# A change to a kernel

A Trainium2 kernel in Tile. Each change is traced through the code before it is run; then its result is given, and at the end why.

## The inputs

From the reference program:

~~~python
D_MODEL = 1024
BATCH = 1
SEQ = 256
DEPTH = 1
MIX_WIDTH = D_MODEL
RWKV_WIDTH = MIX_WIDTH // 2
POOL_WIDTH = MIX_WIDTH - RWKV_WIDTH
HEAD_SIZE = 64
N_HEADS = RWKV_WIDTH // HEAD_SIZE
D_DECAY_LORA = max(32, int(round(1.8 * RWKV_WIDTH ** 0.5 / 32)) * 32)
D_AAA_LORA = max(32, int(round(1.8 * RWKV_WIDTH ** 0.5 / 32)) * 32)
D_GATE_LORA = max(32, int(round(0.6 * RWKV_WIDTH ** 0.8 / 32)) * 32)
POOL_WINDOWS = (2, 4, 8, 16)
N_POOL_GROUPS = len(POOL_WINDOWS)
POOL_GROUP = POOL_WIDTH // N_POOL_GROUPS
D_FF = 256 * ((8 * D_MODEL // 3 + 255) // 256)
SPLIT_SIZES = (RWKV_WIDTH, RWKV_WIDTH, RWKV_WIDTH, D_DECAY_LORA, D_AAA_LORA, D_GATE_LORA, POOL_WIDTH)
RWKV_COLS = sum(SPLIT_SIZES[:6])
IN_COLS = sum(SPLIT_SIZES)
RMS_EPS = 1e-6
GN_EPS = 64e-5
L2_EPS = 1e-12
MIX_WIDTH_2 = D_MODEL
HEAD_DIM = 64
SWA_Q_HEADS = 8
SWA_KV_HEADS = 2
SWA_GROUP = SWA_Q_HEADS // SWA_KV_HEADS
WINDOW = 128
BLOCK = 128
DIFF_HEADS = 4
DIFF_VDIM = 2 * HEAD_DIM
Q_BLOCK = 128
def setup_inputs(seed=0):
    out = dict(first_inputs(seed))
    for name, value in second_inputs(seed + 1).items():
        if name != "x":
            out[name + "_2"] = value
    return out
def setup_inputs(seed=0):
    import zlib
    import numpy as np
    out = dict(_drawn_inputs(seed))
    spreads = {}
    factors = {'w_lora_up': 5.965,
     'a0': 3.165,
     'ln_b': 2.758,
     'g_mix_2': 3.094,
     'sinks_2': 8.0,
     'g_diff_2': 5.406,
     'g_cross_2': 8.0,
     'g_mem_2': 8.0,
     'g_mlp_2': 9.703,
     'g_final_2': 7.953}
    for name, (base, spread) in spreads.items():
        noise = np.random.default_rng([zlib.crc32(name.encode()), seed]).standard_normal(out[name].shape)
        drawn = base * np.exp(spread * noise) if base else spread * noise
        out[name] = __import__('jax').numpy.asarray(drawn.astype(out[name].dtype))
    for name, factor in factors.items():
        out[name] = (out[name] * factor).astype(out[name].dtype)
    return out
~~~

## The kernel

This version passes the check below. Parts that the changes do not touch are left out, as marked.

~~~python
import math
from contextlib import ExitStack
import concourse.bass as bass
import concourse.tile as tile
from concourse import mybir
from concourse._compat import with_exitstack
F32 = mybir.dt.float32
F32R = mybir.dt.float32r
BF16 = mybir.dt.bfloat16
I32 = mybir.dt.int32
AF = mybir.ActivationFunctionType
ALU = mybir.AluOpType
# ... lines 13 to 15 left out
P = 128
S = 256
D = 1024
KC = D // P
FF = 2816
FC = FF // P
FF2 = 4096
FC2 = FF2 // P
NPAIR = 4
CH = 64
NCH = S // CH
KAPPA = math.exp(-0.5)
# ... lines 28 to 33 stand in the diff
_o = 0
for _n in _VEC1024:
    PC[_n] = _o
    _o += 8
for _n in _VEC512:
    PC[_n] = _o
    _o += 4
for _n in ("mu_r", "mu_k", "mu_v"):
    PC[_n] = _o
    _o += 4
for _n, _w in (("mu_wa", 1), ("mu_g", 1), ("g_diff_2", 1), ("lams", 4), ("sinks", 8)):
    PC[_n] = _o
    _o += _w
NPC = _o
# ... lines 48 to 55 left out
for _n, _w in (("bd", 128), ("cen", 128), ("id2", 64), ("ms", 64), ("mi", 64), ("m16", 64), ("m32", 64), ("uu", 256), ("icnt", 64)):
    CR[_n] = (_o, _o + _w)
    _o += _w
NCR = _o
QC = {"wl": (0, 512), "al": (512, 1024), "gl": (1024, 1536), "wp": (1536, 2048)}
NQ = 2048
W_IN_COLS = (
    [(1536, 1600), (1600, 1696)]
    + [(512, 640), (0, 128), (1024, 1152), (640, 768), (128, 256), (1152, 1280)]
    + [(768, 896), (256, 384), (1280, 1408), (896, 1024), (384, 512), (1408, 1536)]
    + [(1696 + 128 * i, 1824 + 128 * i) for i in range(4)]
)
def tiles_of(kc, cols):
    return [(k0, nk, c0, c1) for c0, c1 in cols for k0, nk in kc]
T_FFN_UP = tiles_of([(0, 8)], [(128 * i, 128 * i + 128) for i in range(FC)])
T_FFN_DN = tiles_of([(0, 8), (8, 8), (16, 6)], [(128 * i, 128 * i + 128) for i in range(8)])
T_WIN = tiles_of([(0, 8)], W_IN_COLS)
T_OUT = [(k0, 4, c, c + 256) for k0 in (4, 0) for c in range(0, 1024, 256)]
T_OUT2 = [(k0, 4, c, c + 256) for k0 in (0, 4) for c in range(0, 1024, 256)]
T_IN2 = (
# ... lines 76 to 83 left out
T_UP = tiles_of([(0, 8)], [(128 * i, 128 * i + 128) for i in range(FC2)])
T_DN = tiles_of([(8 * k, 8) for k in range(4)], [(128 * i, 128 * i + 128) for i in range(8)])
class Stream:
    def __init__(self, nc, pools, ap, tiles):
        self.nc, self.pools, self.ap, self.tiles = nc, pools, ap, list(tiles)
        self.at, self.off = 0, 0
    def next(self):
        nc = self.nc
        raw_pool, hi_pool, lo_pool = self.pools
        k0, nk, c0, c1 = self.tiles[self.at]
        self.at += 1
        w = c1 - c0
        n = nk * w
        raw = raw_pool.tile([P, WT], F32, tag="raw", name="raw")
        nc.sync.dma_start(raw[:, :n], self.ap[self.off : self.off + P * n].rearrange("(p n) -> p n", p=P))
        self.off += P * n
        hi = hi_pool.tile([P, WT], F32R, tag="hi", name="hi")
        lo = lo_pool.tile([P, WT], F32R, tag="lo", name="lo")
        nc.scalar.copy(hi[:, :n], raw[:, :n])
        nc.vector.tensor_tensor(lo[:, :n], raw[:, :n], hi[:, :n].bitcast(F32), op=ALU.subtract)
        view = lambda t: t[:, :n].rearrange("p (k c) -> p k c", k=nk)
        return k0, nk, view(hi), view(lo)
# ... lines 106 to 111 stand in the diff
    tmp = ctx.enter_context(tc.tile_pool(name="tmp", bufs=2))
    wraw = ctx.enter_context(tc.tile_pool(name="wraw", bufs=3))
    whi = ctx.enter_context(tc.tile_pool(name="whi", bufs=4))
    wlo = ctx.enter_context(tc.tile_pool(name="wlo", bufs=4))
    ps_mm = ctx.enter_context(tc.tile_pool(name="ps_mm", bufs=4, space=PSUM))
    ps_sm = ctx.enter_context(tc.tile_pool(name="ps_sm", bufs=4, space=PSUM))
    dram = ctx.enter_context(tc.tile_pool(name="dram", bufs=1, space=DRAM))
    wpools = (wraw, whi, wlo)
    def bank(pool=None, name="bank"):
        pool = pool or ps_sm
        return pool.tile([P, 512], F32, tag="b", name=name)
    def mmbank():
        return bank(ps_mm, "mmb")
    par = cons.tile([P, NPC], F32, name="par")
# ... lines 126 to 130 left out
    def pv(name, j=0, w=1):
        return par[:, PC[name] + j : PC[name] + j + w]
# ... lines 133 to 143 left out
    def lookup(name, *args, **kw):
        if table["set"] != name:
            load = A.preload_act_table_set(name).ins
            for u in table["users"]:
                tc.add_manual_dep(load, u.name, NOSYNC, reason="table set")
            table.update(set=name, load=load, users=[])
        ins = A.activation(*args, **kw).ins
        tc.add_manual_dep(ins, table["load"].name, NOSYNC, reason="table set")
        table["users"].append(ins)
    LNEXP = "natural_log_exp_and_others"
    SIGTANH = "sigmoid_and_others"
    SILU = "silu_and_others"
    def rsqrt(mean, eps, n=S, name="rs", pool=None):
        pool = pool or tmp
        l = tmp.tile([P, n], F32, tag="rs_l", name="rs_l", bufs=1)
        y = tmp.tile([P, n], F32, tag="rs_y", name="rs_y", bufs=1)
        lookup(LNEXP, l, mean, AF.Ln, bias=EPS[eps])
        lookup(LNEXP, y, l, AF.Exp, scale=-0.5)
        t = tmp.tile([P, n], F32, tag="rs_t", name="rs_t", bufs=1)
        V.scalar_tensor_tensor(t, mean, float(eps), y, op0=ALU.add, op1=ALU.mult)
        V.tensor_tensor(t, t, y, op=ALU.mult)
        V.tensor_scalar(t, t, -0.5, 1.5, op0=ALU.mult, op1=ALU.add)
        r = pool.tile([P, n], F32, tag=name, name=name, bufs=2 if name == "rs" else 1)
        V.tensor_tensor(r, t, y, op=ALU.mult)
        return r
    def split(dst, j, src, scale=None, eng_hi=None):
        hi, lo = dst[:, j, 0, :], dst[:, j, 1, :]
        if scale is None:
            A.copy(hi, src)
            V.tensor_tensor(lo, src, hi.bitcast(F32), op=ALU.subtract)
        else:
            A.mul(hi, src, scale)
            V.scalar_tensor_tensor(lo, src, scale, hi.bitcast(F32), op0=ALU.mult, op1=ALU.subtract)
    def new_act(name):
        return act.tile([P, KC, 2, S], F32R, tag="act", name=name)
    class SumSq:
        def __init__(self, n=KC):
            self.acc = tmp.tile([P, S], F32, tag="ss_acc", name="ss_acc")
            self.n, self.at = n, 0
        def add(self, src, scale=None):
            last = self.at == self.n - 1
            if last:
                self.last = tmp.tile([P, S], F32, tag="ss_last", name="ss_last", bufs=1)
                if scale is None:
                    A.activation(self.last, src, AF.Square)
                else:
                    A.activation(self.last, src, AF.Square, scale=scale)
            else:
                dst = self.acc
                if self.at:
                    dst = tmp.tile([P, S], F32, tag="ss_sq", name="ss_sq")
                if scale is None:
                    G.tensor_tensor(dst, src, src, op=ALU.mult)
                else:
                    t = tmp.tile([P, S], F32, tag="ss_t", name="ss_t", bufs=1)
                    G.tensor_scalar(t, src, scale, None, op0=ALU.mult)
                    G.tensor_tensor(dst, t, t, op=ALU.mult)
                if self.at:
                    G.tensor_tensor(self.acc, self.acc, dst, op=ALU.add)
            self.at += 1
        def mean(self):
            b = bank()
            PE.matmul(b[:, :S], lhsT=cgv("ones"), rhs=self.acc, start=True, stop=False)
            PE.matmul(b[:, :S], lhsT=cgv("ones"), rhs=self.last, start=False, stop=True)
            return b[:, :S]
    def mm3(dst, hi, lo, x, k, first, last):
        xh, xl = x[:, k, 0, :], x[:, k, 1, :]
# ... lines 211 to 220 stand in the diff
        if xnew is not None:
            split(xnew, j, xj, gain)
        for s, g in ss:
            s.add(xj, g)
    xa = new_act("xa")
    sq0 = act.tile([P, KC, S], F32, tag="act", name="sq0")
    for j in range(KC):
        split(xa, j, xT[:, j, :], pv("ffn1_norm", j))
        G.tensor_tensor(sq0[:, j, :], xT[:, j, :], xT[:, j, :], op=ALU.mult)
# ... lines 230 to 234 left out
    def swiglu(x, norm, n_gate, n_up, n_dn, xnew, gain, ss, mid=None):
# ... lines 236 to 238 left out
        with tc.tile_pool(name="h", bufs=1) as hp, tc.tile_pool(name="ht", bufs=2) as ht:
            h = hp.tile([P, FC, 2, S], F32R, name="h")
            for f in range(FC):
# ... lines 242 to 245 left out
                if f == 0:
                    rstd = norm()
# ... lines 248 to 258 left out
            for j in range(KC):
                b = mmbank()
                for _ in range(3):
                    k0, nk, hi, lo = sd.next()
                    for k in range(nk):
                        mm3(b[:, :S], hi[:, k, :], lo[:, k, :], h, k0 + k, k0 + k == 0, k0 + k == FC - 1)
                residual(j, b[:, :S], 0.5, gain(j), xnew, [(s, g(j) if g else None) for s, g in ss])
    one1 = cons.tile([1, 1], F32, name="one1")
    G.memset(one1, 1.0)
    def per_token(rs, name):
        b = bank()
        for t in range(2):
            PE.matmul(b[:, t : t + 1], lhsT=rs[0:1, t * P : (t + 1) * P], rhs=one1, start=True, stop=True)
# ... lines 272 to 278 stand in the diff
                dst = banks[t]
                for k in range(nk):
                    xh, xl = (x[:, k0 + k, s, t * P : (t + 1) * P] for s in (0, 1))
                    f, l = k0 + k == 0, k0 + k == KC - 1
# ... lines 283 to 288 stand in the diff
        nonlocal mg
        mg = new_act("mg")
        with tc.tile_pool(name="memp", bufs=2) as mp:
            for j in range(KC):
                mt = mp.tile([P, S], F32, name="memT")
# ... lines 294 to 310 stand in the diff
    y = None
    xc = None
    kv_ctx = ExitStack()
    with ExitStack() as rs_ctx:
        rk = rs_ctx.enter_context(tc.tile_pool(name="rk", bufs=1))
        early = ExitStack()
        re_ = early.enter_context(tc.tile_pool(name="re", bufs=1))
        rt = early.enter_context(tc.tile_pool(name="rt", bufs=16))
        def big(name, pool=None):
            return (pool or rk).tile([P, NPAIR, S], F32, name=name)
        def t256(name, w=S):
            return rt.tile([P, w], F32, tag="t", name=name)
# ... lines 323 to 326 left out
        def crv(name):
            return cr[:, CR[name][0] : CR[name][1]]
        def qv(name):
            return qm[:, QC[name][0] : QC[name][1]]
        def hmm(dst, lhsT, rhs, first=True, last=True):
            for h in range(2):
                sl = slice(h * 64, h * 64 + 64)
                PE.matmul(dst[sl], lhsT=lhsT[sl], rhs=rhs[sl], start=first, stop=last, skip_group_check=True)
        st = Stream(nc, wpools, a["win"], T_WIN)
        def shift(ps, np_, mu, dst):
            p = t256("sh_p", S + 1)
            G.memset(p[:np_, 0:1], 0.0)
            V.tensor_tensor(p[:np_, 1:], ps, rstd[:np_], op=ALU.mult)
# ... lines 340 to 390 stand in the diff
            Di, Dv, De = t256("Di"), t256("Dv"), t256("De")
            v2 = lambda x: x.rearrange("p (t s) -> p t s", t=2)
            dm = t256("dm", NCH)
            lookup(LNEXP, v2(Di), cum[:, :, 0, :], AF.Exp, scale=-KAPPA)
            lookup(LNEXP, v2(Dv), cum[:, :, 0, :], AF.Exp, scale=KAPPA)
            lookup(LNEXP, v2(De), cum[:, :, 1, :], AF.Exp, scale=-KAPPA)
            lookup(
                LNEXP,
                dm.rearrange("p (t c) -> p t c", t=2),
                cum[:, :, 1, :].rearrange("p t (c s) -> p t c s", c=2)[:, :, :, 0],
                AF.Exp,
# ... lines 402 to 433 stand in the diff
                bvw = b.rearrange("p (c e t) -> p c e t", c=NCH, e=2)
                for c in range(NCH):
                    hmm(bvw[:, c], lhs[:, p, c * CH : (c + 1) * CH], aqc[:, :, c, :])
            for b, dA, dM in ((bb, AbT, MbT), (bk2, AkT, MkT)):
# ... lines 438 to 478 stand in the diff
        def rows(d, h):
            return d[:, h, 0 : CH * CH].rearrange("u (s t) -> s u t", t=CH)
        def blocks(d):
            fl = d.rearrange("u h n -> (u h n)")
            return bass.AP(fl.tensor, fl.offset, [[HS // 4, P], [CH, 16], [1, 16]])
        def units(tl):
            return tl.rearrange("p a (c t) -> p (a c) t", t=CH)
# ... lines 486 to 509 left out
        for i, src in enumerate((TU, GU)):
            dZ = dram.tile([NU, 2, HS], F32, name=f"dZ{i}")
            for h in range(2):
                G.dma_start(rows(dZ, h), zt[:64, None, 0:CH].to_broadcast((64, NU, CH)))
            A.dma_start(blocks(dZ), src)
            t_ = tgg[:, i]
            for h in range(2):
                A.dma_start(units(t_[h * 64 : (h + 1) * 64]), rows(dZ, h))
            TG.append(t_)
# ... lines 519 to 643 stand in the diff
    def rope_tables():
      with tc.tile_pool(name="rope", bufs=1) as rp:
        posi = rp.tile([P, S], I32, name="posi")
        A.dma_start(posi, a["pos"].partition_broadcast(P))
        ang = rp.tile([P, S], F32, name="ang")
        G.tensor_copy(ang, posi)
        G.tensor_scalar(ang, ang, cgv("invf"), None, op0=ALU.mult)
        n = rp.tile([P, S], F32, name="n")
        MAGIC = 12582912.0
        G.tensor_scalar(n, ang, 1.0 / (2 * PI), None, op0=ALU.mult)
        G.tensor_scalar(n, n, MAGIC, None, op0=ALU.add)
        G.tensor_scalar(n, n, MAGIC, None, op0=ALU.subtract)
# ... lines 656 to 668 left out
        G.tensor_tensor(ang, ang, t, op=ALU.add)
# ... lines 670 to 672 left out
    ss, ssg = SumSq(), SumSq()
# ... lines 674 to 678 left out
    with ExitStack() as at_ctx:
        ak = at_ctx.enter_context(tc.tile_pool(name="ak", bufs=1))
        at = at_ctx.enter_context(tc.tile_pool(name="at", bufs=2))
# ... lines 682 to 698 left out
        o2 = new_act("o2")
        st = Stream(nc, wpools, a["win2"], T_IN2)
        def rope(b, pool, name, bufs=None):
            t1 = at.tile([P, S], F32, tag="ro1", name="ro1")
# ... lines 703 to 720 left out
        V.tensor_tensor(mean2, ssg.mean(), r1, op=ALU.mult)
        V.tensor_tensor(mean2, mean2, r1, op=ALU.mult)
        r2 = rsqrt(mean2, 1e-5, name="rs_2", pool=ak)
        rho = ak.tile([P, S], F32, name="rho")
        V.tensor_tensor(rho, r1, r2, op=ALU.mult)
# ... lines 726 to 728 left out
        V.tensor_tensor(crs, cosT, rho, op=ALU.mult)
        srs = ak.tile([P, S], F32, name="srs")
        V.tensor_tensor(srs, sinT, rho, op=ALU.mult)
# ... lines 732 to 735 left out
        for c in range(2):
            bs = [mmbank(), mmbank()]
# ... lines 738 to 753 left out
        def exps(bs, negm):
            e = at.tile([P, 2, 384], F32, tag="e", name="e")
            den = at.tile([P, 2, 2], F32, tag="den", name="den")
            for h in range(2):
                for bl_ in range(2):
                    lookup(
                        LNEXP, e[:, h, BLK[bl_]], bs[h][:, BLK[bl_]], AF.Exp,
                        bias=negm[:, h, bl_ : bl_ + 1], scale=0.125, accum_out=den[:, h, bl_ : bl_ + 1],
# ... lines 762 to 771 left out
        def swa(g, q):
            bs = [scores(q, kaM, h, 0) for h in range(2)]
# ... lines 774 to 795 left out
        def diff(h, q, kM):
            bs = [scores(q, kM, c, 1) for c in range(2)]
# ... lines 798 to 817 left out
            b2 = bank()
            PE.matmul(b2[:, :S], lhsT=cgv("ones128"), rhs=sq, start=True, stop=True)
            rd = rsqrt(b2[:, :S], 1e-5)
            on = at.tile([P, S], F32, tag="on", name="on")
            V.scalar_tensor_tensor(on, bO[:, :S], gd, rd, op0=ALU.mult, op1=ALU.mult)
            split(o2, 4 + h, on)
        for g in range(4):
            if g < 3:
                b = mmbank()
                proj_tile(st, xd, b[:, :S])
                qa.append(rope(b, at, "qr", 3))
            swa(g, qa[g])
        for h in range(4):
            b = mmbank()
            proj_tile(st, xd, b[:, :S])
            kM = masked(rope(b, at, "kr"), "kdM", 2)
            b = mmbank()
            proj_tile(st, xd, b[:, :S])
# ... lines 836 to 842 stand in the diff
            qc = at.tile([P, 2, S], F32, tag="qc", name="qc")
            bq = [mmbank(), mmbank()]
            for i in range(2):
                proj_tile(st, xe, bq[i][:, :S])
            if h == 0:
                rstd = rsqrt(ss.mean(), 1e-5)
            for i in range(2):
                V.tensor_tensor(qc[:, i, :], bq[i][:, :S], rstd, op=ALU.mult)
            bS_ = bank()
# ... lines 852 to 874 left out
            for i in range(2):
                for mt in range(2):
                    PE.matmul(
                        bO[:, i * S : (i + 1) * S],
                        lhsT=Vm[:, mt, h * 256 + i * P : h * 256 + (i + 1) * P],
                        rhs=pT[:, mt, :],
                        start=mt == 0,
                        stop=mt == 1,
                    )
            for i in range(2):
# ... lines 885 to 891 stand in the diff
        st = Stream(nc, wpools, a["up"], T_UP)
        sd = Stream(nc, wpools, a["dn"], T_DN)
        ahead = []
        for f_ in range(2):
            ahead.append(mmbank())
            proj_tile(st, xf, ahead[f_][:, :S])
        rstd = rsqrt(ss.mean(), 1e-5)
# ... lines 899 to 910 left out
        ss = SumSq()
        for j in range(KC):
            b = mmbank()
            for _ in range(4):
                k0, nk, hi, lo = sd.next()
# ... lines 916 to 921 left out
        rstd = rsqrt(ss.mean(), 1e-5)
        for j in range(KC):
            (G if j in (1, 4, 6) else V).tensor_tensor(og[:, 1, j, :], og[:, 0, j, :], rstd, op=ALU.mult)
            if j in (3, 5, 7):
                js = slice({3: 0, 5: 4, 7: 6}[j], j + 1)
# ... lines 927 to 951 left out
    same = (p[:, None] // 64) == (p[None, :] // 64)
# ... lines 953 to 964 left out
    put(cr, CR, "icnt", np.tile(cnt.reshape(1, 64), (P, 1)))
    return cg, cb, cr
def _layout(i):
# ... lines 968 to 971 left out
    par = np.zeros((P, NPC), f)
# ... lines 973 to 1008 left out
    def pair(o1, o2):
# ... lines 1010 to 1044 left out
~~~

## The check

Each version is built for the chip and then run in the instruction-level simulator with its race detector on. The run must end, and the outputs must be finite and agree with the reference within bounds. A version can fail by a data race, a semaphore race, a deadlock, NaN or inf, wrong values, a read of memory that it has not written, or a refusal by the build. The simulator fills memory that was never written with NaN and refuses most reads of bytes that still belong to an earlier tile. Tile gives a tile its slot at its first write; tiles of one tag take their slots in the order in which the code first writes them, while other ready work may be reordered; a deadlock over slots is found when the kernel is built.

## Change 1, to the kernel above

~~~diff
--- before.py
+++ after.py
@@ -28,6 +28,7 @@
 LAM_INIT = 0.8 - 0.6 * math.exp(-0.3 * 0)
 PI = math.pi
 WT = 1024
+FILL = (64, 2, 4, 2, 1, 2, 3, 2, 2)
 _VEC1024 = ["ffn1_norm", "mix_norm", "ffn2_norm", "final_norm", "g_mix_2", "g_cross_2", "g_mem_2", "g_mlp_2", "g_final_2"]
 _VEC512 = ["a0", "k_k", "k_a", "r_k", "ln_w", "ln_b", "pool_scale"]
 PC = {}
@@ -106,6 +107,7 @@
 @with_exitstack
 def tile_kernel(ctx: ExitStack, tc: tile.TileContext, a, out: bass.AP, dump=None):
     nc = tc.nc
+    ctx.enter_context(tc.manual_schedule(engines={mybir.EngineType.PE}))
     V, A, G, PE = nc.vector, nc.scalar, nc.gpsimd, nc.tensor
     cons = ctx.enter_context(tc.tile_pool(name="cons", bufs=1))
     act = ctx.enter_context(tc.tile_pool(name="act", bufs=3))
@@ -211,10 +213,26 @@
         PE.matmul(dst, lhsT=hi, rhs=xh, start=first, stop=False, skip_group_check=True)
         PE.matmul(dst, lhsT=hi, rhs=xl, start=False, stop=False, skip_group_check=True)
         PE.matmul(dst, lhsT=lo, rhs=xh, start=False, stop=last, skip_group_check=True)
-    def proj_tile(st, x, dst, m=P):
+    def g_proj(st, x, dst, m=P):
         k0, nk, hi, lo = st.next()
         for k in range(nk):
             mm3(dst, hi[:, k, :m], lo[:, k, :m], x, k0 + k, k0 + k == 0, k0 + k == KC - 1)
+            yield
+    def proj_tile(st, x, dst, m=P):
+        for _ in g_proj(st, x, dst, m):
+            pass
+    class Filler:
+        def __init__(self, *gens):
+            self.gens = list(gens)
+        def __call__(self, n):
+            while n > 0 and self.gens:
+                try:
+                    next(self.gens[0])
+                    n -= 1
+                except StopIteration:
+                    self.gens.pop(0)
+        def drain(self):
+            self(1 << 30)
     def residual(j, ps, scale, gain, xnew, ss, ssgain=None):
         xj = xT[:, j, :]
         V.scalar_tensor_tensor(xj, ps, float(scale), xj, op0=ALU.mult, op1=ALU.add)
@@ -272,7 +290,7 @@
         r = tmp.tile([P, 2], F32, tag=name, name=name, bufs=1)
         V.tensor_copy(r, b[:, :2])
         return r
-    def proj_n(st, x, banks, ntile):
+    def g_proj_n(st, x, banks, ntile):
         for i in range(ntile):
             k0, nk, hi, lo = st.next()
             for t in range(2):
@@ -283,6 +301,10 @@
                     PE.matmul(dst, lhsT=xh, rhs=hi[:, k, :], start=f, stop=False, skip_group_check=True)
                     PE.matmul(dst, lhsT=xl, rhs=hi[:, k, :], start=False, stop=False, skip_group_check=True)
                     PE.matmul(dst, lhsT=xh, rhs=lo[:, k, :], start=False, stop=l, skip_group_check=True)
+                    yield
+    def proj_n(st, x, banks, ntile):
+        for _ in g_proj_n(st, x, banks, ntile):
+            pass
     mg = None
     memss = SumSq()
     def memory_operand():
@@ -294,17 +316,35 @@
                 A.dma_start(mt, a["mem"][:, j, :])
                 split(mg, j, mt, pv("g_mem_2", j))
                 memss.add(mt)
-    def memory_kv(rm, rmN, KmT, Vm):
+    def g_memory_kv(rm, rmN, KmT, Vm):
         st = Stream(nc, wpools, a["ckv"], T_CKV)
         for j in range(KC):
             b = mmbank()
-            proj_tile(st, mg, b[:, :S])
+            yield from g_proj(st, mg, b[:, :S])
             V.tensor_tensor(KmT[:, j, :], b[:, :S], rm, op=ALU.mult)
         for j in range(4):
             bs = [mmbank(), mmbank()]
-            proj_n(st, mg, [b[:, :S] for b in bs], 2)
+            yield from g_proj_n(st, mg, [b[:, :S] for b in bs], 2)
             for t in range(2):
                 A.mul(Vm[:, t, j * 256 : (j + 1) * 256], bs[t][:, :S], rmN[:, t : t + 1])
+    def g_out_first(st, src, banks):
+        for q in range(4):
+            k0, nk, hi, lo = st.next()
+            for jj in range(2):
+                for k in range(nk):
+                    js = slice(jj * P, (jj + 1) * P)
+                    mm3(banks[q][:, jj * S : (jj + 1) * S], hi[:, k, js], lo[:, k, js], src, k0 + k, jj == 0 and k == 0, False)
+                    yield
+    def out_second(st, src, banks, scale, gain, xnew, ss):
+        for q in range(4):
+            k0, nk, hi, lo = st.next()
+            for jj in range(2):
+                for k in range(nk):
+                    js = slice(jj * P, (jj + 1) * P)
+                    mm3(banks[q][:, jj * S : (jj + 1) * S], hi[:, k, js], lo[:, k, js], src, k0 + k, False, k == nk - 1)
+            for jj in range(2):
+                j = 2 * q + jj
+                residual(j, banks[q][:, jj * S : (jj + 1) * S], scale, gain(j), xnew, [(s, None) for s in ss])
     xb = new_act("xb")
     ss = SumSq()
     swiglu(xa, first_rstd, "g1", "u1", "d1", xb, lambda j: pv("mix_norm", j), [(ss, None)], mid=memory_operand)
@@ -340,51 +380,32 @@
             d = t256("sh_d")
             G.tensor_tensor(d[:np_], p[:np_, :S], p[:np_, 1:], op=ALU.subtract)
             V.scalar_tensor_tensor(dst, d[:np_], mu, p[:np_, 1:], op0=ALU.mult, op1=ALU.add)
-        bwa, bgl = mmbank(), mmbank()
-        proj_tile(st, xb, bwa[:64, :S], 64)
-        proj_tile(st, xb, bgl[:96, :S], 96)
-        rstd = rsqrt(ss.mean(), 1e-6)
-        rm = rsqrt(memss.mean(), 1e-5, name="rs_m", pool=rk)
-        rmN = per_token(rm, "rmN")
-        pwa = re_.tile([P, S], F32, name="pwa")
-        shift(bwa[:64, :S], 64, par[:64, PC["mu_wa"] : PC["mu_wa"] + 1], pwa[:64])
-        pgl = re_.tile([P, S], F32, name="pgl")
-        shift(bgl[:96, :S], 96, par[:96, PC["mu_g"] : PC["mu_g"] + 1], pgl[:96])
-        tw = re_.tile([P, S], F32, name="tw")
-        G.memset(tw[32:33], 1.0)
-        lookup(SIGTANH, tw[:32], pwa[:32], AF.Tanh)
-        sgl = re_.tile([P, S], F32, name="sgl")
-        lookup(SIGTANH, sgl[:96], pgl[:96], AF.Sigmoid)
-        sig = re_.tile([P, 2, 512], F32, name="sig")
-        for t in range(2):
-            bz = bank()
-            PE.matmul(bz, lhsT=tw[:33, t * P : (t + 1) * P], rhs=qv("wl")[:33], start=True, stop=True)
-            lookup(SIGTANH, sig[:, t, :], bz, AF.Sigmoid)
+        def c4(ap):
+            return ap.rearrange("p (c t) -> p c t", c=NCH)
+        def bc(m, n=NCH):
+            return m[:, None, :].to_broadcast((P, n, m.shape[1]))
         aq = [rk.tile([P, 2, S], F32, name=f"aq{p}") for p in range(NPAIR)]
         bh, kh, vT = big("bh", re_), big("kh", re_), big("vT", re_)
         gl, gb = big("gl"), big("gb")
         f = rk.tile([P, NPAIR, NCH], F32, name="f")
         Vn, Bn, Kn = big("Vn"), big("Bn"), big("Kn")
         AbT, AkT, MbT, MkT = big("AbT"), big("AkT"), big("MbT"), big("MkT")
-        for p in range(NPAIR):
+        pwa = re_.tile([P, S], F32, name="pwa")
+        pgl = re_.tile([P, S], F32, name="pgl")
+        tw = re_.tile([P, S], F32, name="tw")
+        G.memset(tw[32:33], 1.0)
+        sgl = re_.tile([P, S], F32, name="sgl")
+        sig = re_.tile([P, 2, 512], F32, name="sig")
+        pair = [{} for _ in range(NPAIR)]
+        def proj_one(nm, p):
+            b = mmbank()
+            proj_tile(st, xb, b[:, :S])
+            dst = vT[:, p, :] if nm == "mu_v" else t256(nm)
+            pair[p][nm] = dst
+            return lambda: shift(b[:, :S], P, pv(nm, p), dst)
+        def cum_part(p):
+            bcum = bank()
             cs = slice(p * P, (p + 1) * P)
-            ba = bank()
-            PE.matmul(ba[:, :S], lhsT=qv("al")[32:64, cs], rhs=pwa[32:64], start=True, stop=True)
-            PE.matmul(ba[:, S:], lhsT=qv("gl")[:96, cs], rhs=sgl[:96], start=True, stop=True)
-            lookup(SIGTANH, bh[:, p, :], ba[:, :S], AF.Sigmoid, bias=pv("a0", p))
-            V.tensor_copy(gl[:, p, :], ba[:, S:])
-        def c4(ap):
-            return ap.rearrange("p (c t) -> p c t", c=NCH)
-        def bc(m, n=NCH):
-            return m[:, None, :].to_broadcast((P, n, m.shape[1]))
-        for p in range(NPAIR):
-            cs = slice(p * P, (p + 1) * P)
-            bk, br, bv = mmbank(), mmbank(), mmbank()
-            kp, rp_, vp = t256("kp"), t256("rp"), vT[:, p, :]
-            for b, nm, dst in ((bk, "mu_k", kp), (br, "mu_r", rp_), (bv, "mu_v", vp)):
-                proj_tile(st, xb, b[:, :S])
-                shift(b[:, :S], P, pv(nm, p), dst)
-            bcum = bank()
             for t in range(2):
                 PE.matmul(bcum[:, t * 256 : (t + 1) * 256], lhsT=sig[:, t, cs], rhs=crv("uu"), start=True, stop=True)
             cum = bcum.rearrange("p (t e s) -> p t e s", t=2, e=2)
@@ -402,32 +423,41 @@
                 scale=KAPPA,
             )
             V.tensor_tensor(f[:, p, 0 : NCH - 1], c4(Di)[:, 0 : NCH - 1, CH - 1], dm[:, 1:NCH], op=ALU.mult)
+            pair[p].update(Di=Di, Dv=Dv, De=De)
+        def key_part(p):
+            q = pair[p]
+            kp = q["mu_k"]
             sq = t256("sq")
             A.activation(sq, kp, AF.Square, scale=pv("k_k", p))
             bs = bank()
+            q["bs"] = bs
             PE.matmul(bs[:, :S], lhsT=crv("bd"), rhs=sq, start=True, stop=True)
             ms = t256("ms")
             V.tensor_scalar(ms, bs[:, :S], 1e-24 / 64, None, op0=ALU.max)
             rn = rsqrt(ms, 0.0)
             kk = t256("kk")
             V.scalar_tensor_tensor(kk, kp, pv("k_k", p), rn, op0=ALU.mult, op1=ALU.mult)
-            V.scalar_tensor_tensor(aq[p][:, 0, :], kk, -0.125, De, op0=ALU.mult, op1=ALU.mult)
-            V.tensor_tensor(aq[p][:, 1, :], rp_, Di, op=ALU.mult)
+            V.scalar_tensor_tensor(aq[p][:, 0, :], kk, -0.125, q["De"], op0=ALU.mult, op1=ALU.mult)
             t1 = t256("t1")
             V.scalar_tensor_tensor(t1, kk, 0.125, bh[:, p, :], op0=ALU.mult, op1=ALU.mult)
             t2 = t256("t2")
             V.tensor_scalar(t2, bh[:, p, :], -1.0, pv("k_a", p), op0=ALU.add, op1=ALU.mult)
-            G.tensor_tensor(bh[:, p, :], t1, Dv, op=ALU.mult)
+            G.tensor_tensor(bh[:, p, :], t1, q["Dv"], op=ALU.mult)
             kf = t256("kf")
             V.scalar_tensor_tensor(kf, t2, 1.0, kp, op0=ALU.add, op1=ALU.mult)
-            G.tensor_tensor(kh[:, p, :], kf, Dv, op=ALU.mult)
+            G.tensor_tensor(kh[:, p, :], kf, q["Dv"], op=ALU.mult)
+            V.tensor_tensor(aq[p][:, 1, :], q["mu_r"], q["Di"], op=ALU.mult)
             t3 = t256("t3")
-            V.scalar_tensor_tensor(t3, rp_, pv("r_k", p), kf, op0=ALU.mult, op1=ALU.mult)
-            PE.matmul(bs[:, S:], lhsT=crv("bd"), rhs=t3, start=True, stop=True)
+            V.scalar_tensor_tensor(t3, q["mu_r"], pv("r_k", p), kf, op0=ALU.mult, op1=ALU.mult)
+            q["t3"] = t3
+        def bonus_part(p):
+            bs = pair[p]["bs"]
+            PE.matmul(bs[:, S:], lhsT=crv("bd"), rhs=pair[p]["t3"], start=True, stop=True)
             t4 = t256("t4")
-            V.scalar_tensor_tensor(t4, bs[:, S:], 64.0, vp, op0=ALU.mult, op1=ALU.mult)
+            V.scalar_tensor_tensor(t4, bs[:, S:], 64.0, vT[:, p, :], op0=ALU.mult, op1=ALU.mult)
             V.scalar_tensor_tensor(gb[:, p, :], t4, pv("ln_b", p), gl[:, p, :], op0=ALU.add, op1=ALU.mult)
             G.tensor_scalar(gl[:, p, :], gl[:, p, :], pv("ln_w", p), None, op0=ALU.mult)
+        def score_part(p):
             bb, bk2 = bank(), bank()
             aqc = aq[p].rearrange("p e (c t) -> p e c t", c=NCH)
             for lhs, b in ((bh, bb), (kh, bk2)):
@@ -438,41 +468,100 @@
                 bvw = b.rearrange("p (c e t) -> p c e t", c=NCH, e=2)
                 V.tensor_tensor(c4(dA[:, p, :]), bvw[:, :, 0, :], bc(crv("ms")), op=ALU.mult)
                 V.tensor_tensor(c4(dM[:, p, :]), bvw[:, :, 1, :], bc(crv("mi")), op=ALU.mult)
+        def form_part(p):
             bn1, bn2 = bank(), bank()
-            for src, b, o in ((bh, bn1, 0), (kh, bn1, S), (vT, bn2, 0)):
+            for src, b, o in ((vT, bn2, 0), (bh, bn1, 0), (kh, bn1, S)):
                 for c in range(NCH):
                     hmm(b[:, o + c * CH : o + (c + 1) * CH], src[:, p, c * CH : (c + 1) * CH], crv("id2"))
+            A.copy(Vn[:, p, :], bn2[:, :S])
             A.copy(Bn[:, p, :], bn1[:, :S])
             A.copy(Kn[:, p, :], bn1[:, S:])
-            A.copy(Vn[:, p, :], bn2[:, :S])
-        y = new_act("y")
-        for g_ in range(4):
-            b = mmbank()
-            proj_tile(st, xb, b[:, :S])
-            win = 2 << g_
-            pp = t256("pp")
-            V.tensor_tensor(pp, b[:, :S], rstd, op=ALU.mult)
-            cur = pp
-            sh = 1
-            while sh < win:
-                nx = t256("pw")
-                G.tensor_copy(nx[:, :sh], cur[:, :sh])
-                G.tensor_tensor(nx[:, sh:], cur[:, sh:], cur[:, : S - sh], op=ALU.add)
-                cur = nx
-                sh *= 2
-            po = t256("po")
-            V.scalar_tensor_tensor(po, cur, 1.0 / win, pp, op0=ALU.mult, op1=ALU.subtract)
-            V.tensor_tensor(po[:, :16], cur[:, :16], crv("icnt")[:, g_ * 16 : (g_ + 1) * 16], op=ALU.mult)
-            V.tensor_tensor(po[:, :16], po[:, :16], pp[:, :16], op=ALU.subtract)
-            bm = bank()
-            PE.matmul(bm[:, :S], lhsT=qv("wp")[:, g_ * P : (g_ + 1) * P], rhs=po, start=True, stop=True)
-            split(y, 4 + g_, bm[:, :S], pv("pool_scale", g_))
+        bwa, bgl = mmbank(), mmbank()
+        proj_tile(st, xb, bwa[:64, :S], 64)
+        proj_tile(st, xb, bgl[:96, :S], 96)
+        rstd = rsqrt(ss.mean(), 1e-6)
+        shift(bwa[:64, :S], 64, par[:64, PC["mu_wa"] : PC["mu_wa"] + 1], pwa[:64])
+        shift(bgl[:96, :S], 96, par[:96, PC["mu_g"] : PC["mu_g"] + 1], pgl[:96])
+        rm = rsqrt(memss.mean(), 1e-5, name="rs_m", pool=rk)
+        lookup(SIGTANH, tw[:32], pwa[:32], AF.Tanh)
+        lookup(SIGTANH, sgl[:96], pgl[:96], AF.Sigmoid)
+        proj_one("mu_k", 0)()
+        proj_one("mu_r", 0)()
+        for t in range(2):
+            bz = bank()
+            PE.matmul(bz, lhsT=tw[:33, t * P : (t + 1) * P], rhs=qv("wl")[:33], start=True, stop=True)
+            lookup(SIGTANH, sig[:, t, :], bz, AF.Sigmoid)
+        for p in range(NPAIR):
+            cs = slice(p * P, (p + 1) * P)
+            ba = bank()
+            PE.matmul(ba[:, :S], lhsT=qv("al")[32:64, cs], rhs=pwa[32:64], start=True, stop=True)
+            PE.matmul(ba[:, S:], lhsT=qv("gl")[:96, cs], rhs=sgl[:96], start=True, stop=True)
+            lookup(SIGTANH, bh[:, p, :], ba[:, :S], AF.Sigmoid, bias=pv("a0", p))
+            V.tensor_copy(gl[:, p, :], ba[:, S:])
+        rmN = per_token(rm, "rmN")
+        proj_one("mu_v", 0)()
+        cum_part(0)
+        for p in range(NPAIR):
+            if p + 1 < NPAIR:
+                proj_one("mu_k", p + 1)()
+                key_part(p)
+                proj_one("mu_r", p + 1)()
+                cum_part(p + 1)
+                proj_one("mu_v", p + 1)()
+                bonus_part(p)
+                score_part(p)
+                form_part(p)
+            else:
+                y = new_act("y")
+                pooled = {}
+                def pool_proj(g_):
+                    b = mmbank()
+                    proj_tile(st, xb, b[:, :S])
+                    win = 2 << g_
+                    pp = t256("pp")
+                    V.tensor_tensor(pp, b[:, :S], rstd, op=ALU.mult)
+                    cur = pp
+                    sh = 1
+                    while sh < win:
+                        nx = t256("pw")
+                        G.tensor_copy(nx[:, :sh], cur[:, :sh])
+                        G.tensor_tensor(nx[:, sh:], cur[:, sh:], cur[:, : S - sh], op=ALU.add)
+                        cur = nx
+                        sh *= 2
+                    po = t256("po")
+                    V.scalar_tensor_tensor(po, cur, 1.0 / win, pp, op0=ALU.mult, op1=ALU.subtract)
+                    V.tensor_tensor(po[:, :16], cur[:, :16], crv("icnt")[:, g_ * 16 : (g_ + 1) * 16], op=ALU.mult)
+                    V.tensor_tensor(po[:, :16], po[:, :16], pp[:, :16], op=ALU.subtract)
+                    pooled[g_] = po
+                def pool_mix(g_):
+                    bm = bank()
+                    PE.matmul(bm[:, :S], lhsT=qv("wp")[:, g_ * P : (g_ + 1) * P], rhs=pooled[g_], start=True, stop=True)
+                    split(y, 4 + g_, bm[:, :S], pv("pool_scale", g_))
+                pool_proj(3)
+                key_part(p)
+                pool_proj(2)
+                pool_proj(1)
+                pool_mix(3)
+                bonus_part(p)
+                score_part(p)
+                pool_proj(0)
+                form_part(p)
+                pool_mix(2)
+                pool_mix(1)
+                pool_mix(0)
         early.close()
         kvp = kv_ctx.enter_context(tc.tile_pool(name="kvp", bufs=1, side="right"))
         KmT = kvp.tile([P, KC, S], F32, name="KmT")
         Vm = kvp.tile([P, 2, D], F32, name="Vm")
+        rl = rs_ctx.enter_context(tc.tile_pool(name="rl", bufs=1))
         rt = rs_ctx.enter_context(tc.tile_pool(name="rt2", bufs=10))
-        r2k = rs_ctx.enter_context(tc.tile_pool(name="r2k", bufs=4))
+        r2k = rs_ctx.enter_context(tc.tile_pool(name="r2k", bufs=6))
+        st_out = Stream(nc, wpools, a["wout"], T_OUT)
+        banks_out = []
+        def g_wout():
+            banks_out.extend(mmbank() for _ in range(4))
+            yield from g_out_first(st_out, y, banks_out)
+        fill = Filler(g_memory_kv(rm, rmN, KmT, Vm), g_wout())
         tgg = act.tile([P, 3, NPAIR, S], F32, tag="act", name="tgg")
         HS = CH * CH + CH
         NU = NPAIR * NCH
@@ -519,125 +608,142 @@
         T16, G16 = TG
         G64 = tgg[:, 2]
         HB = NPAIR * S // 2
-        for q in range(2):
-            ps_ = slice(2 * q, 2 * q + 2)
-            def bank8():
-                b = bank()
-                return b, b.rearrange("p (n t) -> p n t", t=CH)
-            def flat2(tl):
-                return tl.rearrange("p a b -> p (a b)") if len(tl.shape) == 3 else tl
-            def n8(tl):
-                return flat2(tl).rearrange("p (n t) -> p n t", t=CH)
-            Tc, Gc = flat2(T16[:, ps_, :]), flat2(G16[:, ps_, :])
-            Ab2 = flat2(AbT[:, ps_, :])
-            for lv, mname in enumerate(("m16", "m32")):
-                Y_ = r2k.tile([P, HB], F32, tag="t", name="lvY")
-                G.tensor_tensor(n8(Y_), n8(Ab2), bc(crv(mname), 8), op=ALU.mult)
-                b1, b1v = bank8()
-                for n in range(8):
-                    hmm(b1v[:, n], n8(Y_)[:, n], n8(Tc)[:, n])
-                P1 = r2k.tile([P, HB], F32, tag="t", name="lvP")
-                A.copy(P1, b1)
-                b2, b2v = bank8()
-                for n in range(8):
-                    hmm(b2v[:, n], n8(P1)[:, n], n8(Gc)[:, n])
-                if lv == 0:
-                    b3, b3v = bank8()
-                    for n in range(8):
-                        hmm(b3v[:, n], n8(Gc)[:, n], n8(P1)[:, n])
-                    Tn, Gn = r2k.tile([P, HB], F32, tag="t", name="lvT"), r2k.tile([P, HB], F32, tag="t", name="lvG")
-                    V.tensor_tensor(Gn, b2, Gc, op=ALU.add)
-                    V.tensor_tensor(Tn, b3, Tc, op=ALU.add)
-                    Tc, Gc = Tn, Gn
-                else:
-                    V.tensor_tensor(flat2(G64[:, ps_, :]), b2, Gc, op=ALU.add)
+        halves = [slice(0, 2), slice(2, 4)]
+        def flat(tl):
+            return tl.rearrange("p a b -> p (a b)") if len(tl.shape) == 3 else tl
+        def n8(tl):
+            return flat(tl).rearrange("p (n t) -> p n t", t=CH)
+        def products(lhsT, rhs):
+            b = bank()
+            bv = b.rearrange("p (n t) -> p n t", t=CH)
+            for n in range(8):
+                hmm(bv[:, n], n8(lhsT)[:, n], n8(rhs)[:, n])
+            return b
+        def half(name):
+            return r2k.tile([P, HB], F32, tag="t", name=name)
+        Y16 = rl.tile([P, NPAIR, S], F32, name="Y16")
+        for q in halves:
+            G.tensor_tensor(n8(Y16[:, q, :]), n8(AbT[:, q, :]), bc(crv("m16"), 8), op=ALU.mult)
+        for q in halves:
+            G.tensor_tensor(n8(AbT[:, q, :]), n8(AbT[:, q, :]), bc(crv("m32"), 8), op=ALU.mult)
+        fill(FILL[0])
+        P1 = []
+        for q in halves:
+            b = products(Y16[:, q, :], T16[:, q, :])
+            P1.append(half("P1"))
+            A.copy(P1[-1], b)
+        fill(FILL[1])
+        T32, G32 = [], []
+        for i, q in enumerate(halves):
+            b = products(P1[i], G16[:, q, :])
+            G32.append(half("G32"))
+            V.tensor_tensor(G32[i], b, flat(G16[:, q, :]), op=ALU.add)
+            b = products(G16[:, q, :], P1[i])
+            T32.append(half("T32"))
+            V.tensor_tensor(T32[i], b, flat(T16[:, q, :]), op=ALU.add)
+        fill(FILL[2])
+        P2 = []
+        for i, q in enumerate(halves):
+            b = products(AbT[:, q, :], T32[i])
+            P2.append(half("P2"))
+            A.copy(P2[-1], b)
+        fill(FILL[3])
+        for i, q in enumerate(halves):
+            b = products(P2[i], G32[i])
+            V.tensor_tensor(flat(G64[:, q, :]), b, G32[i], op=ALU.add)
+        def half_bank():
+            b = bank()
+            return b, b[:, :S].rearrange("p (n t) -> p n t", t=CH)
+        def t4(name):
+            return t256(name).rearrange("p (n t) -> p n t", t=CH)
+        def norm_one(c, bY):
+            yc = t256("yc")
+            A.copy(yc, bY[:, :S])
+            def centre():
+                b2 = bank()
+                PE.matmul(b2[:, :S], lhsT=crv("cen"), rhs=yc, start=True, stop=True)
+                ysq = t256("ysq")
+                A.activation(ysq, b2[:, :S], AF.Square)
+                def variance():
+                    b3 = bank()
+                    PE.matmul(b3[:, :S], lhsT=crv("bd"), rhs=ysq, start=True, stop=True)
+                    rg = rsqrt(b3[:, :S], 64e-5)
+                    cc = slice(c * CH, (c + 1) * CH)
+                    yn = t256("yn")
+                    V.tensor_tensor(yn, b2[:, :S], rg, op=ALU.mult)
+                    ynv = yn.rearrange("p (n t) -> p n t", t=CH)
+                    V.tensor_tensor(ynv, ynv, gl[:, :, cc], op=ALU.mult)
+                    V.tensor_tensor(ynv, ynv, gb[:, :, cc], op=ALU.add)
+                    A.copy(y[:, 0:4, 0, cc], ynv)
+                    V.tensor_tensor(y[:, 0:4, 1, cc], ynv, y[:, 0:4, 0, cc].bitcast(F32), op=ALU.subtract)
+                return variance
+            return centre
+        def scores_of_values(c):
+            b, bR = half_bank()
+            cc = slice(c * CH, (c + 1) * CH)
+            for p in range(NPAIR):
+                hmm(bR[:, p], AkT[:, p, cc], Vn[:, p, cc], p == 0, c == 0)
+            return bR
+        bR = scores_of_values(0)
         Sst = None
+        centre = None
         for c in range(NCH):
             cc = slice(c * CH, (c + 1) * CH)
-            p4 = lambda b: b[:, :S].rearrange("p (n t) -> p n t", t=CH)
-            b = bank()
-            bR = p4(b)
+            more = c < NCH - 1
+            if Sst is not None:
+                for p in range(NPAIR):
+                    hmm(bR[:, p], aq[p][:, 0, cc], Sst[:, p, :], False, True)
+            R = t4("R")
+            V.tensor_copy(R, bR)
+            bYf, bY = half_bank()
             for p in range(NPAIR):
-                hmm(bR[:, p], AkT[:, p, cc], Vn[:, p, cc], True, Sst is None)
+                hmm(bY[:, p], Vn[:, p, cc], MkT[:, p, cc], p == 0, False)
                 if Sst is not None:
-                    hmm(bR[:, p], aq[p][:, 0, cc], Sst[:, p, :], False, True)
-            R = t256("R").rearrange("p (n t) -> p n t", t=CH)
-            V.tensor_copy(R, bR)
-            b = bank()
-            bSA = p4(b)
+                    hmm(bY[:, p], Sst[:, p, :], aq[p][:, 1, cc], False, False)
+            fill(FILL[4])
+            _, bSA = half_bank()
             for p in range(NPAIR):
                 hmm(bSA[:, p], G64[:, p, cc], R[:, p])
-            SA = t256("SA").rearrange("p (n t) -> p n t", t=CH)
+            SA = t4("SA")
             V.tensor_copy(SA, bSA)
-            Snew = None
-            if c < NCH - 1:
-                b = bank()
-                bS = p4(b)
+            variance = centre() if centre else None
+            if more:
+                fb = f[:, :, c][:, :, None].to_broadcast((P, NPAIR, CH))
+                if Sst is not None:
+                    Sf = t4("Sf")
+                    G.tensor_tensor(Sf, Sst, fb, op=ALU.mult)
+                _, bS = half_bank()
                 for p in range(NPAIR):
-                    hmm(bS[:, p], Kn[:, p, cc], Vn[:, p, cc], True, False)
+                    hmm(bS[:, p], Kn[:, p, cc], Vn[:, p, cc], p == 0, False)
+            fill(FILL[5])
+            if more:
+                for p in range(NPAIR):
                     hmm(bS[:, p], Bn[:, p, cc], SA[:, p], False, True)
-                Snew = t256("Sst").rearrange("p (n t) -> p n t", t=CH)
-                fb = f[:, :, c][:, :, None].to_broadcast((P, NPAIR, CH))
+                Snew = t4("Sst")
                 V.tensor_tensor(Snew, bS, fb, op=ALU.mult)
                 if Sst is not None:
-                    Sf = t256("Sf").rearrange("p (n t) -> p n t", t=CH)
-                    G.tensor_tensor(Sf, Sst, fb, op=ALU.mult)
                     V.tensor_tensor(Snew, Snew, Sf, op=ALU.add)
-            b = bank()
-            bY = p4(b)
             for p in range(NPAIR):
-                hmm(bY[:, p], Vn[:, p, cc], MkT[:, p, cc], True, False)
-                if Sst is not None:
-                    hmm(bY[:, p], Sst[:, p, :], aq[p][:, 1, cc], False, False)
                 hmm(bY[:, p], SA[:, p], MbT[:, p, cc], False, True)
-            Sst = Snew
-            yc = t256("yc")
-            A.copy(yc, b[:, :S])
-            b2 = bank()
-            PE.matmul(b2[:, :S], lhsT=crv("cen"), rhs=yc, start=True, stop=True)
-            ysq = t256("ysq")
-            A.activation(ysq, b2[:, :S], AF.Square)
-            b3 = bank()
-            PE.matmul(b3[:, :S], lhsT=crv("bd"), rhs=ysq, start=True, stop=True)
-            rg = rsqrt(b3[:, :S], 64e-5)
-            yn = t256("yn")
-            V.tensor_tensor(yn, b2[:, :S], rg, op=ALU.mult)
-            ynv = yn.rearrange("p (n t) -> p n t", t=CH)
-            V.tensor_tensor(ynv, ynv, gl[:, :, cc], op=ALU.mult)
-            V.tensor_tensor(ynv, ynv, gb[:, :, cc], op=ALU.add)
-            A.copy(y[:, 0:4, 0, cc], ynv)
-            V.tensor_tensor(y[:, 0:4, 1, cc], ynv, y[:, 0:4, 0, cc].bitcast(F32), op=ALU.subtract)
+            centre = norm_one(c, bYf)
+            if variance:
+                variance()
+            if more:
+                bR = scores_of_values(c + 1)
+                Sst = Snew
+            fill(FILL[6])
+        fill(FILL[7])
+        variance = centre()
+        fill(FILL[8])
+        variance()
+        fill.drain()
         if dump:
             for nm, t_ in (("gl", gl), ("gb", gb), ("AbT", AbT), ("T16", T16), ("G16", G16), ("G64", G64), ("kh", kh), ("bh", bh), ("vT", vT), ("Vn", Vn)):
                 if nm in dump:
                     nc.sync.dma_start(dump[nm], t_)
-        memory_kv(rm, rmN, KmT, Vm)
-    def out_proj(name, tiles, src, scale, gain, xnew, ss):
-        st = Stream(nc, wpools, a[name], tiles)
-        banks = [mmbank() for _ in range(4)]
-        order = []
-        for half in range(2):
-            for q in range(4):
-                k0, nk, hi, lo = st.next()
-                for jj in range(2):
-                    dst = banks[q][:, jj * S : (jj + 1) * S]
-                    for k in range(nk):
-                        mm3(
-                            dst,
-                            hi[:, k, jj * P : (jj + 1) * P],
-                            lo[:, k, jj * P : (jj + 1) * P],
-                            src,
-                            k0 + k,
-                            half == 0 and jj == 0 and k == 0,
-                            half == 1 and k == nk - 1,
-                        )
-                if half == 1:
-                    for jj in range(2):
-                        j = 2 * q + jj
-                        residual(j, banks[q][:, jj * S : (jj + 1) * S], scale, gain(j), xnew, [(s, None) for s in ss])
     xc = new_act("xc")
     ss = SumSq()
-    out_proj("wout", T_OUT, y, 1.0, lambda j: pv("ffn2_norm", j), xc, [ss])
+    out_second(st_out, y, banks_out, 1.0, lambda j: pv("ffn2_norm", j), xc, [ss])
     ssc = ss
     cosT = kvp.tile([P, S], F32, name="cosT")
     sinT = kvp.tile([P, S], F32, name="sinT")
@@ -836,7 +942,10 @@
             diff(h, rope(b, at, "qr", 3), kM)
         xe = new_act("xe")
         ss = SumSq()
-        out_proj("wout2", T_OUT2, o2, 1.0, lambda j: pv("g_cross_2", j), xe, [ss])
+        st = Stream(nc, wpools, a["wout2"], T_OUT2)
+        banks = [mmbank() for _ in range(4)]
+        Filler(g_out_first(st, o2, banks)).drain()
+        out_second(st, o2, banks, 1.0, lambda j: pv("g_cross_2", j), xe, [ss])
         o3 = new_act("o3")
         st = Stream(nc, wpools, a["cq"], T_CQ)
         for h in range(4):
@@ -885,7 +994,10 @@
                 split(o3, 2 * h + i, bO[:, i * S : (i + 1) * S])
         xf = new_act("xf")
         ss = SumSq()
-        out_proj("co", T_OUT2, o3, 1.0, lambda j: pv("g_mlp_2", j), xf, [ss])
+        st = Stream(nc, wpools, a["co"], T_OUT2)
+        banks = [mmbank() for _ in range(4)]
+        Filler(g_out_first(st, o3, banks)).drain()
+        out_second(st, o3, banks, 1.0, lambda j: pv("g_mlp_2", j), xf, [ss])
     kv_ctx.close()
     with tc.tile_pool(name="h2", bufs=1) as hp, tc.tile_pool(name="ht", bufs=2) as ht:
         h = hp.tile([P, FC2, 2, S], F32R, name="h2")
~~~

### Trace

1. The diff, hunk by hunk.
 - `FILL`: nine counts.
 - `tc.manual_schedule(engines={PE})`: TensorE keeps code order.
 - `proj_tile` becomes a wrapper over `g_proj`; `Filler` is new.
 - `proj_n` becomes a wrapper over `g_proj_n`.
 - `memory_kv` becomes a generator; `g_out_first` and `out_second` replace `out_proj`.
 - The projection phase is cut into `proj_one`, `cum_part`, `key_part`, `bonus_part`, `score_part`, `form_part`, `pool_proj`, `pool_mix` (tag `t` with 16 slots, ps_mm and ps_sm 4 banks each, `Stream` over `T_WIN`).
 - New pool `rl`; `r2k` goes from 4 to 6 slots; `fill` is built.
 - The level products and the chunk scan are rewritten (ps_sm banks, tag `t` with 10 slots).
 - `wout`, `wout2` and `co` go through the two new functions.

2. Generators and fill counts. `g_memory_kv` yields 8 x 8 = 64 times in its first loop, if each tile there holds eight K blocks (the `T_CKV` lines are left out). `g_wout` yields 4 x 2 x 4 = 32. The fills ask for 64 + 2 + 4 + 2 + 4 x (1 + 2 + 3) + 2 + 2 = 100, and `fill.drain()` takes the rest, so `KmT`, `Vm` and all of `banks_out` are issued before `out_second`. `banks_out.extend(mmbank() ...)` runs only once the memory generator is exhausted. By then every ps_mm bank it used has its `V.tensor_tensor` or `A.mul` reader in the code, so four banks can be had. This closes.

3. Output projection flags. In bank q the first matmul has `jj == 0 and k == 0`. By the Trainium skill's PSUM page a `first_mm` matmul clears the written-bits of the whole bank over the quadrants it writes, and later matmuls without it overwrite where the bit is clear. So `jj=1` first overwrites columns 256 to 511, then adds. `out_second` passes first=False and adds onto both halves. `T_OUT` has k0=4 first, reading `y[:,4:8]`, and k0=0 last, reading the scan's blocks; `T_OUT2` has 0 then 4. Each first part takes four tiles and each second part four, which is the whole list of eight. This closes.

4. Scan flags. `scores_of_values(c)` starts at p=0 only; p=1 to 3 find clear bits and overwrite; at c>=1 `aq[p][:, 0, cc]` by `Sst` adds. Was the old start on every p needed? No: `hmm` covers both 64-partition halves at p=0, so all four quadrants are cleared. `bY` does p0 start, p0 add, p1 overwrite, p1 add, and after the fill `SA` by `MbT` adds. `bS` is started by `Kn` products and closed by `Bn` by `SA`. No other group starts in those banks in between. At c=0 `Sst` is None, the score group stops at once and `bY` skips the state; at c=3 `more` is false and `Snew` is not read. This closes.

5. Scan slots. In ps_sm at a middle chunk: `bR` frees at the copy to `R`, `bY` stays, `bSA` frees at `SA`, then `b2`, `bS`, and after `Snew` frees `bS`, `b3`. The highest count is four at most. Tag `t`: old `Sst`, `R`, `SA`, previous `yc`, `ysq`, `Sf`, `Snew`, new `yc`, `yn` total nine even when none is counted as released, against ten. No cycle here.

6. Level products. `Y16` takes AbT times `m16` before AbT is masked in place by `m32`; the later readers of AbT are `products(AbT...)`, which need the m32 form. Live halves are P1 (2), G32 (2), T32 (2), six of six, and P2 comes after P1's last read and needs those slots only. G64 = P2·G32 + G32 matches the removed second level. This closes.

7. Space. `Y16` adds 4 KiB and two `r2k` slots 4 KiB, all after `early.close()` gives back `bh`, `kh`, `vT`, `sig` and sixteen `t` slots, over 32 KiB. The full total needs left-out allocations, so it cannot be formed.

8. Projection order against the weight stream. `Stream.next` has no column argument: it takes `self.tiles[self.at]` and advances `self.off`. `W_IN_COLS`, which the diff leaves alone, lists (1536,1600), (1600,1696), then 512, 0, 1024 (k0, r0, v0), 640, 128, 1152 (k1, r1, v1), and so on, then 1696 + 128i for i = 0, 1, 2, 3. The new calls are bwa, bgl, `mu_k` 0, `mu_r` 0, `mu_v` 0, `mu_k` 1, `mu_r` 1, `mu_v` 1, up to `mu_v` 3 at p=2. These fourteen agree with the list.

9. The pool tiles. The last iteration calls `pool_proj(3)`, `pool_proj(2)`, `pool_proj(1)`, `pool_proj(0)`. Each does `proj_tile(st, xb, b[:, :S])` and so receives the next tile: call 3 gets entry 14, columns 1696 to 1824, which is group 0. Does anything map it back? Inside, `win = 2 << g_` gives 16 for g_=3, `pooled[3] = po`, and `pool_mix(3)` uses `qv("wp")[:, 384:512]`, `pv("pool_scale", 3)` and writes `y` block 7. The removed loop ran `for g_ in range(4)`, so in the passing code entry 14 went to window 2, mix matrix 0 and block 4. Now group 0's projection is averaged over 16 and mixed with group 3's matrix; group 3's is averaged over 2; groups 1 and 2 swap in the same way. Packing is done in left-out lines, but neither it nor the tile list is in the diff, and the passing order fixes what it holds. Shapes agree (8 x 128 columns each), so no check of shape intervenes.

10. Projection slots. Before `key_part(p)`, tag `t` holds `mu_k`, `mu_r`, `Di`, `Dv`, `De` and the next `mu_k`: six, plus seven temporaries, 13 of 16. In ps_sm `bs` stays from `key_part` to `bonus_part` with `bcum` beside it; then `bb`, `bk2`, `bn1`, `bn2` follow. `y` takes the third `act` slot beside `xb` and `mg`; `tgg` takes `xb`'s after `pool_proj(0)`. Nothing waits on itself.

11. Weighing. No hang, stale read or unordered access follows from the printed lines; all data is initialised, so results stay finite. The swap in step 9 is certain on every schedule and corrupts blocks 4 to 7 of `y`, half of the input to `wout`, hence the residual stream. The forecast is a run that ends with finite but wrong outputs.

Verdict before the run: it gives wrong values (chance of passing: 4 in 100).

### Result

The version deadlocked.

~~~text
DeadlockException: Deadlock detected!
Tile ss_last_2498 (needed by I-2499, InstActivation from kernel.py::190) is waiting for a slot of tag 'ss_last' (without tag= or offset=, a tile's tag is its name) of pool 'tmp' (bufs=1); all of that tag's slots are held by ss_last_1772.
Tile hi_2870 (needed by I-2872, InstTensorCopy from kernel.py::103) is waiting for a slot of tag 'hi' (without tag= or offset=, a tile's tag is its name) of pool 'whi' (bufs=4); all of that tag's slots are held by hi_2645, hi_2683, hi_2752, hi_2802.
Tile raw_3079 (needed by I-3080, InstDMACopy from kernel.py::99) is waiting for a slot of tag 'raw' (without tag= or offset=, a tile's tag is its name) of pool 'wraw' (bufs=3); all of that tag's slots are held by raw_2868, raw_2918, raw_3011.
If the tiles on a line above must be live at the same time, raise bufs= for their tag or give some of them another tag.
  line 1152, in kernel: with tile.TileContext(nc) as tc:
~~~

## Trying a fix

The message has ss_last_2498 waiting for the only slot of ss_last, held by ss_last_1772. Two sums are in play: memss, likely filled in the middle of the first swiglu, gives 1772; ss, ended by its last residual, gives 2498. 1772 frees only after memss.mean(). The code issues ss.mean(), whose second matmul reads 2498, first; manual_schedule now holds TensorE to that order, so each waits for the other. The old scheduler could issue memss.mean() earlier. The hi and raw lines are weights queued behind the stalled TensorE. A repair must issue memss.mean() before ss.mean(); a second ss_last slot would cost space. The later ss/ssg pair takes ss.mean() first, for r1. Step 9's swap, hidden so far, is mended by reversing the pool entries of W_IN_COLS.

~~~diff
--- before.py
+++ after.py
@@ -65,5 +65,5 @@
     + [(512, 640), (0, 128), (1024, 1152), (640, 768), (128, 256), (1152, 1280)]
     + [(768, 896), (256, 384), (1280, 1408), (896, 1024), (384, 512), (1408, 1536)]
-    + [(1696 + 128 * i, 1824 + 128 * i) for i in range(4)]
+    + [(1696 + 128 * i, 1824 + 128 * i) for i in (3, 2, 1, 0)]
 )
 def tiles_of(kc, cols):
@@ -480,8 +480,8 @@
         proj_tile(st, xb, bwa[:64, :S], 64)
         proj_tile(st, xb, bgl[:96, :S], 96)
+        rm = rsqrt(memss.mean(), 1e-5, name="rs_m", pool=rk)
         rstd = rsqrt(ss.mean(), 1e-6)
         shift(bwa[:64, :S], 64, par[:64, PC["mu_wa"] : PC["mu_wa"] + 1], pwa[:64])
         shift(bgl[:96, :S], 96, par[:96, PC["mu_g"] : PC["mu_g"] + 1], pgl[:96])
-        rm = rsqrt(memss.mean(), 1e-5, name="rs_m", pool=rk)
         lookup(SIGTANH, tw[:32], pwa[:32], AF.Tanh)
         lookup(SIGTANH, sgl[:96], pgl[:96], AF.Sigmoid)
~~~

The memory mean's matmuls need no later tile, so ss_last_1772 frees before TensorE reaches the matmul that reads its successor; no slot is added. Reversing the four pool entries gives pool_proj(3) its own columns, provided the left-out packing follows T_WIN; the offsets in those tuples serve no printed kernel line, so that is likely. The remaining risk is another wait of TensorE's code order in left-out lines of the attention part. A pass is more likely than not. Chance of passing: 75 in 100.

The patched version passed the check.

The run confirms the two hunks together (simulated, not run on a chip); neither was tested alone. The reorder cures the wait without a slot, but `rstd`'s matmuls now stand behind the memory mean's. "A repair must issue" is too strong: the try itself names a second slot. That `swiglu` runs `mid` before its residuals, that `r1` needs `ss.mean()` first, and that the packing follows `T_WIN`, are guesses at left-out lines; the pass fits the first and the third.

## Why change 1 failed

The deciding rule is the message's slot wait: where a single-slot tile is freed by an instruction on the pinned engine, that engine must reach this instruction before the one that needs the next tile. In the passing kernel the two means stood in the same order, but TensorE was not pinned, so `memss.mean()`'s matmuls could pass the waiting one; that is inferred, not shown by a run.

The second fault's rule comes from `Stream.next`: tiles come in list order, so the calls and `W_IN_COLS` must agree.

On a chip. The build stops while the instructions are being ordered, so no program exists and nothing reaches a chip.

The trace in hindsight. No step visited the pair. Step 1 noted "TensorE keeps code order", yet no later step asked which slot had been freed only by reordering matmuls. Step 10 closed with "Nothing waits on itself" after counting `t`, ps_sm and `act` slots, and step 11 repeated "No hang"; both are false. The single-slot tags of `tmp`, whose lines are unchanged, were not counted in any step. The printed code gave the signs: `bufs=1` on `ss_last`, two `SumSq` objects, and `ss.mean()` called before `memss.mean()`.

Step 9's swap of the pool groups follows from the printed tile list, but the deadlock stopped the build before any value was computed, so step 11's forecast of a run that ends was wrong. The patched version mends the swap as well; no run shows it alone. The counts in steps 5 and 6 hold as far as they go.

To carry over. When a change pins an engine to code order, list each tag whose slots are freed by instructions on that engine. Check that, in the engine's code order, the last use of a tile that gives up its slot does not stand behind an instruction that needs the tile waiting for that slot, directly or through another engine.
